# A change to a kernel

A Trainium2 kernel in raw Bass. Each change is traced through the code before it is run; then its result is given, and at the end why.

## The inputs

From the reference program:

~~~python
D_MODEL = 1024
BATCH = 1
SEQ = 256
DEPTH = 1
HEAD_DIM = 64
DIL_GROUPS = ((128, 1), (512, 4), (2048, 16))
N_DIL_GROUPS = 3
DIL_HEADS = 4
MOBA_HEADS = 8
MOBA_BLOCK = 256
MOBA_TOPK = 3
MOBA_Q_CHUNK = 16
N_SELF_HEADS = N_DIL_GROUPS * DIL_HEADS + MOBA_HEADS
REL_BUCKETS = 32
REL_MAX_DIST = 2048
N_MEM = 256
CROSS_HEADS = 4
CROSS_HEAD_DIM = 128
PEER_HEADS = 8
PEER_N_KEYS = 128
PEER_N_EXPERTS = PEER_N_KEYS * PEER_N_KEYS
PEER_KEY_DIM = 256
PEER_TOPK = 16
PEER_TOKEN_CHUNK = 128
RMS_EPS = 1e-6
NEG_INF = -1e30
DIL_WIDTH = N_DIL_GROUPS * 3 * DIL_HEADS * HEAD_DIM
MOBA_WIDTH = 3 * MOBA_HEADS * HEAD_DIM
GATE_WIDTH = 2 * D_MODEL
IN_COLS = DIL_WIDTH + MOBA_WIDTH + GATE_WIDTH
kernel_name = 'hybrid_dilated_moba_peer_layer'
_drawn_inputs = setup_inputs
def setup_inputs(seed: int = 0) -> dict:
    key = jax.random.key(seed)
    ks = jax.random.split(key, 20)
    f32 = jnp.float32
    D = D_MODEL
    def nrm(k, shape, scale):
        return jax.random.normal(k, shape, f32) * scale
    def gain(k, shape):
        return 1.0 + 0.05 * jax.random.normal(k, shape, f32)
    wa = DIL_HEADS * HEAD_DIM
    wb = MOBA_HEADS * HEAD_DIM
    wc = CROSS_HEADS * CROSS_HEAD_DIM
    return {
        'x': nrm(ks[0], (BATCH, SEQ, D), 1.0),
        'mem': nrm(ks[1], (BATCH, N_MEM, D), 1.0),
        'rel_bias': nrm(ks[2], (REL_BUCKETS, N_SELF_HEADS), 0.5),
        'g_mix': gain(ks[3], (DEPTH, D)),
        'w_in': nrm(ks[4], (DEPTH, D, IN_COLS), D ** -0.5),
        'b_gate': nrm(ks[5], (DEPTH, GATE_WIDTH), 0.02),
        'w_branch_a': nrm(ks[6], (DEPTH, wa, D), wa ** -0.5),
        'w_branch_b': nrm(ks[7], (DEPTH, wb, D), wb ** -0.5),
        'w_out': nrm(ks[8], (DEPTH, D, D), D ** -0.5),
        'g_cross': gain(ks[9], (DEPTH, D)),
        'g_mem': gain(ks[10], (DEPTH, D)),
        'w_q_cross': nrm(ks[11], (DEPTH, D, wc), D ** -0.5),
        'w_kv_cross': nrm(ks[12], (DEPTH, D, 2 * wc), D ** -0.5),
        'w_o_cross': nrm(ks[13], (DEPTH, wc, D), wc ** -0.5),
        'g_ffn': gain(ks[14], (DEPTH, D)),
        'w_q_peer': nrm(ks[15], (DEPTH, D, PEER_HEADS * PEER_KEY_DIM), D ** -0.5),
        'peer_sub_keys': nrm(ks[16], (DEPTH, 2, PEER_N_KEYS, PEER_KEY_DIM // 2), (PEER_KEY_DIM // 2) ** -0.5),
        'peer_u': nrm(ks[17], (DEPTH, PEER_N_EXPERTS, D), D ** -0.5),
        'peer_v': nrm(ks[18], (DEPTH, PEER_N_EXPERTS, D), 0.5),
        'g_final': gain(ks[19], (D,)),
    }
def setup_inputs(seed=0):
    import zlib
    import numpy as np
    out = dict(_drawn_inputs(seed))
    spreads = {}
    factors = {'b_gate': 5.849, 'g_cross': 2.932}
    for name, (base, spread) in spreads.items():
        noise = np.random.default_rng([zlib.crc32(name.encode()), seed]).standard_normal(out[name].shape)
        drawn = base * np.exp(spread * noise) if base else spread * noise
        out[name] = jnp.asarray(drawn.astype(out[name].dtype))
    for name, factor in factors.items():
        out[name] = (out[name] * factor).astype(out[name].dtype)
    return out
~~~

## The kernel

This version passes the check below. Parts that the changes do not touch are left out, as marked.

~~~python
from contextlib import ExitStack
import numpy as np
import concourse.bass as bass
from concourse import mybir
ALU = mybir.AluOpType
ACT = mybir.ActivationFunctionType
AX = mybir.AxisListType
F32 = mybir.dt.float32
F32R = mybir.dt.float32r
U32 = mybir.dt.uint32
P = 128
D = 1024
S = 256
TILES = S // P
CHUNKS = D // P
HEAD_DIM = 64
DIL_HEADS, DIL_GROUPS = 4, 3
MOBA_HEADS = 8
SELF_HEADS = DIL_HEADS * DIL_GROUPS + MOBA_HEADS
SOFTMAXES = DIL_HEADS + MOBA_HEADS
CROSS_HEADS, CROSS_DIM = 4, 128
PEER_HEADS, PEER_KEYS, TOPK = 8, 128, 16
EPS = 1e-6
MASKED = -1e30
LINE = 383
LINE_PAD = 384
LINE_COPIES = 16
LINE_AFTER = "qkv4"
BIAS_BEHIND = [f"qkv{5 + a}" for a in range(P // LINE_COPIES)]
MEM_AFTER = "qkv3"
MEM_NORM_AT = 4
PAIR_ROWS = [(0, 1, 16), (1, 1, 8), (2, 1, 5), (3, 1, 4), (4, 1, 3), (5, 3, 2), (8, 8, 1)]
PAIRS = sum(n * w for _, n, w in PAIR_ROWS)
BEST_ROWS = [(0, 1, 0, 8), (1, 1, 0, 4), (2, 2, 0, 2), (4, 4, 0, 1)]
OTHER_ROWS = [(0, 1, 8, 8), (1, 1, 4, 4), (2, 1, 2, 3), (3, 1, 2, 2), (4, 1, 1, 2), (5, 3, 1, 1), (8, 8, 0, 1)]
BEST_PAIRS = sum(n * w for _, n, _, w in BEST_ROWS)
PANEL = 2048
GATE_ORDER = [0, 1, 2, 5, 6, 7, 3, 4]
PANELS = ([f"qkv{j}" for j in range(15)] + [f"gate{j}" for j in GATE_ORDER]
          + ["branch_a", "branch_b0", "branch_b1", "kv0", "kv1"] + [f"out{j}" for j in range(4)] + ["kv2", "kv3"]
          + [f"qcross{j}" for j in range(2)] + [f"ocross{j}" for j in range(2)]
          + [f"qpeer{j}" for j in range(PEER_HEADS)])
RAW_RING = 2
SPLIT_RING = 3
RING = 8
GROUP = 2
DIAGS = 4
UNITS = TILES * PEER_HEADS
SLOTS = UNITS * TOPK
BUFFERS = 16
SINGLES_FROM = 8
HALVED = 2
OWN_PLACE_OVER = 2
AHEAD = 2
# ... lines 55 to 60 stand in the diff
ROUTE_AT = {}
for part_of_route in (over_slots(1, 0, 10), over_slots(2, 11, 21), over_slots(3, 26, 37), over_slots(4, 38, 50),
                      over_slots(5, 51, 65), over_slots(6, 66, 79)):
    ROUTE_AT.update(part_of_route)
GATES_AT = {13: 1, 25: 2, 42: 3, 56: 4, 70: 5}
SPLIT_LO_AT = {15: 3, 27: 4, 39: 5, 52: 6, 66: 7}
SPLIT_HI_BEHIND = {4: 3, 11: 4, 17: 5, 23: 6, 30: 7}
QUERY_BEHIND = {8: 3, 14: 4, 20: 5, 27: 6, 34: 7}
SOFTMAX_BEHIND = {3: 2, 8: 3, 17: 4, 23: 5, 31: 6, 38: 7}
LAST_SPLIT = PANELS.index("qpeer2")
OWN_PLACE = SPLIT_RING
QUERY_UNITS = PEER_HEADS - QUERIES_FIRST
ALL_FROM = QUERY_UNITS * TOPK
BANKS = 4
IN_Y = ("turn_mem0", "turn_cross0")
WARMING = 8
LOW_CUT = 1024
OVER_ARENA = {"qpeer0": 16384, "qpeer2": 18432, "qkv2": 12800}
LOADED_EARLY = {"qkv2": None, "qpeer0": None, "qpeer2": None, "qpeer5": 6, "qpeer6": 7, "qpeer7": 1}
EARLY_BEHIND = {"out1": "qpeer0", "kv0": "qpeer5", "kv1": "qpeer6", "kv2": "qpeer2", "qpeer4": "qpeer7"}
RAW_LOADED = [name for name in PANELS if name not in LOADED_EARLY]
FIRST_BUFFERS = [0, 5, 8, 2, 3, 4, 9, 10, 11, 12, 13]
JOINS = {52: 6, 68: 7, ALL_FROM + 5: 1, ALL_FROM + 6: 14, ALL_FROM + 7: 15}
def ring_order():
    waiting, user = list(FIRST_BUFFERS), {}
    buffers, before = [], []
    for n in range(ALL_FROM + TOPK):
        b = JOINS[n] if n in JOINS else waiting.pop(0)
        waiting.append(b)
        buffers.append(b)
        before.append(user.get(b))
        user[b] = n
    return buffers, before
BUFFER_OF_SLOT, SLOT_BEFORE = ring_order()
PLACE_OF = {"ocross1": OWN_PLACE, "qpeer0": PANELS.index("qcross0") % SPLIT_RING,
            "qpeer1": PANELS.index("qcross1") % SPLIT_RING}
LAST_PLACE = PANELS.index("ocross0") % SPLIT_RING
PANEL_BEFORE = {"qpeer0": "qcross0", "qpeer1": "qcross1", "qpeer2": "ocross0"}
def split_place(n):
    if PANELS[n] in PLACE_OF:
        return PLACE_OF[PANELS[n]]
    return n % SPLIT_RING if n < LAST_SPLIT else LAST_PLACE
def place_free_behind(n):
    name = PANELS[n]
    if name == "ocross1":
        return "turn_cross3"
    before = PANEL_BEFORE.get(name, PANELS[n - SPLIT_RING if n < LAST_SPLIT else n - 1])
    return last_product_of_panel(before)
def self_softmax_heads(r):
    if r < DIL_HEADS:
        return [g * DIL_HEADS + r for g in range(DIL_GROUPS)]
    return [DIL_HEADS * DIL_GROUPS + r - DIL_HEADS]
def self_slots(r):
    if r < DIL_HEADS:
        return [r * DIL_GROUPS + g for g in range(DIL_GROUPS)]
    return [DIL_HEADS * DIL_GROUPS + r - DIL_HEADS]
GATE_AFTER_SCORES = {0: 0, 1: 1, 3: 2, 5: 5, 7: 6, 9: 7, 11: 3}
# ... lines 118 to 197 left out
PRODUCTS = product_order()
# ... lines 199 to 208 left out
def build(nc, x_in, mem_in, rel_bias, panels, keys_in, experts, gain_cols, gain_rows, ident_in,
          onehot_in, mask_in, iota_in, out):
    with ExitStack() as ctx:
        def sb(name, shape, dt=F32):
            return ctx.enter_context(nc.sbuf_tensor(name, shape, dt))
        def sem(name):
            return ctx.enter_context(nc.semaphore(name))
        line_dram = nc.dram_tensor("line_scratch", [LINE_COPIES, SELF_HEADS, LINE_PAD], F32)
        x = sb("x", [P, TILES, D])
        raw = sb("raw", [P, RAW_RING, PANEL])
        with (nc.sbuf_tensor("w_hi", [P, SPLIT_RING, PANEL], F32R) as w_hi,
              nc.sbuf_tensor("w_lo", [P, SPLIT_RING, PANEL], F32R) as w_lo,
              nc.sbuf_tensor("o_hi", [P, CHUNKS, S], F32R) as o_hi,
              nc.sbuf_tensor("o_lo", [P, CHUNKS, S], F32R) as o_lo):
            pass
        late_ring = sb("late_ring", [P, 2 * SPLIT_RING + 2, 2 * D])
        h_hi = sb("h_hi", [P, CHUNKS, S], F32R)
        h_lo = sb("h_lo", [P, CHUNKS, S], F32R)
        ident = sb("ident", [P, P])
        gains = sb("gains", [P, 48])
        half_b = sb("half_b", [P, 16])
        iota = sb("iota", [P, PAIRS])
        keysT = sb("keysT", [P, 2, PEER_KEYS])
        qpT = sb("qpT", [P, 2, 2, S])
        work = sb("work", [P, TOPK * PAIRS])
        neg_max = sb("neg_max", [P, SOFTMAXES, TILES])
        row_max = sb("row_max", [P, SOFTMAXES, TILES])
        row_sum = sb("row_sum", [P, SOFTMAXES, TILES])
        row_inv = sb("row_inv", [P, SOFTMAXES, TILES])
        c_neg = sb("c_neg", [P, CROSS_HEADS, TILES])
        c_sum = sb("c_sum", [P, CROSS_HEADS, TILES])
        c_inv = sb("c_inv", [P, CROSS_HEADS, TILES])
        sumsq = sb("sumsq", [P, 5, TILES])
        meansq = sb("meansq", [P, 5, TILES])
        root = sb("root", [P, 5, TILES])
        rstd = sb("rstd", [P, 5, TILES])
        spare = sb("spare", [P, 1])
        half_sq = sb("half_sq", [P, 3])
        ffn_sq = sb("ffn_sq", [P, 2 * TILES])
        key_cur = sb("key_cur", [P, 2, PEER_KEYS])
        key_rest = sb("key_rest", [P, 2, PEER_KEYS])
        ranked = sb("ranked", [P, 2, 2, TOPK])
        ranked_i = sb("ranked_i", [P, 2, TOPK], U32)
        pairs = sb("pairs", [P, 2, PAIRS])
        pairs_rest = sb("pairs_rest", [P, PAIRS])
        top = sb("top", [P, TOPK])
        top_at = sb("top_at", [P, TOPK], U32)
        top_atf = sb("top_atf", [P, TOPK])
        expert_f = sb("expert_f", [P, TOPK])
        expert = sb("expert", [P, AHEAD, TOPK], U32)
        neg_top = sb("neg_top", [P, 1])
        top_exp = sb("top_exp", [P, TOPK])
        top_sum = sb("top_sum", [P, 1])
        top_inv = sb("top_inv", [P, 1])
        gate = sb("gate", [P, AHEAD, TOPK])
        dots = sb("dots", [P, TOPK])
        acts = sb("acts", [P, TOPK])
# ... lines 266 to 271 stand in the diff
            pass
        arena = sb("arena", [P, 22528])
        def part(at, *shape):
            n = int(np.prod(shape))
            flat = arena[:, at:at + n]
            if len(shape) == 1:
                return flat
            names = "abc"[:len(shape)]
            return flat.rearrange(f"p ({' '.join(names)}) -> p {' '.join(names)}",
                                  **{k: v for k, v in zip(names, shape)})
        qT = part(0, SELF_HEADS // 2, S)
        kT = part(2560, SELF_HEADS // 2, S)
        vv = part(5120, TILES, SELF_HEADS * HEAD_DIM)
        bias = part(7680, SELF_HEADS, S)
        probs = part(12800, SELF_HEADS, 384)
        gates = part(0, 2 * CHUNKS, S)
        probsT = part(7680, 8, 384)
        line = part(18944, LINE_PAD)
        line_mask = part(19328, LINE_PAD)
        onehot = part(19712, LINE_PAD)
        rel_sb = part(20096, SELF_HEADS)
        keys_rows = part(20160, 2, PEER_KEYS)
        mem_rows = part(20480, TILES, D)
        qcT = part(0, CROSS_HEADS, S)
        c_probs = part(1024, CROSS_HEADS, TILES * S)
        c_probsT = part(3072, 2, TILES * S)
        cross_xn = part(5120, TILES, D)
        ckT = part(9216, CROSS_HEADS, S)
        cV = part(10240, TILES, CROSS_HEADS * CROSS_DIM)
        pick = work[:].rearrange("p (k c) -> p k c", k=TOPK)
        ring = part(0, RING, 2 * D)
        scores = arena[:, 16384:16384 + TILES * PEER_HEADS * 2 * PEER_KEYS]
        h_rows = part(20480, TILES, D)
        g_ffn_row = part(17408, D)
        g_final_row = raw[:, RAW_LOADED.index("qpeer4") % RAW_RING, 0:D]
        LATE = [2 * SPLIT_RING, 2 * SPLIT_RING + 1] + [
            i * SPLIT_RING + j for j in (PLACE_OF["qpeer0"], PLACE_OF["qpeer1"], LAST_PLACE) for i in range(2)]
        def at_buffer(b):
            return ring[:, b, :] if b < RING else late_ring[:, LATE[b - RING], :]
        def buffer_of(u, s):
            first = isinstance(u, int) and u < QUERY_UNITS
            return BUFFER_OF_SLOT[u * TOPK + s if first else ALL_FROM + s]
# ... lines 314 to 319 stand in the diff
        gained = slot(UNITS - 1, 1)[:, 0:512]
        def landed_count(u, s):
            if isinstance(u, int) and u < QUERY_UNITS:
# ... lines 323 to 329 stand in the diff
            place = split_place(n)
            return (own_hi[:], own_lo[:]) if place == OWN_PLACE else (w_hi[:, place, :], w_lo[:, place, :])
        def raw_panel(n):
            name = PANELS[n]
            if name not in LOADED_EARLY:
                return raw[:, RAW_LOADED.index(name) % RAW_RING, :]
            if name in OVER_ARENA:
                return part(OVER_ARENA[name], PANEL)
            return at_buffer(LOADED_EARLY[name])
        ps = ctx.enter_context(nc.psum_tensor("ps", [P, BANKS, 512], F32))
        y = ctx.enter_context(nc.psum_tensor("y", [P, TILES, D], F32))
        first_in = sem("first_in")
        spare_set = sem("spare_set")
        small_in = sem("small_in")
        x_loaded = [sem(f"x_loaded{t}") for t in range(TILES)]
        mem_loaded = sem("mem_loaded")
        panel_in = [sem(f"panel_in{i}") for i in range(RAW_RING)]
        early_in = {name: sem(f"early_in_{name}") for name in LOADED_EARLY}
        w_hi_ready = sem("w_hi_ready")
        w_lo_ready = sem("w_lo_ready")
        high_ready = sem("high_ready")
        line_out = sem("line_out")
        bias_in = sem("bias_in")
        rows_in = sem("rows_in")
        final_row_in = sem("final_row_in")
        product_ready = sem("product_ready")
        taken = {"act": sem("taken_act"), "dve": sem("taken_dve")}
        sumsq_ready = sem("sumsq_ready")
        meansq_ready = sem("meansq_ready")
        root_ready = sem("root_ready")
        rstd_ready = sem("rstd_ready")
        xn_ready = sem("xn_ready")
        half_b_ready = sem("half_b_ready")
        warm_set = sem("warm_set")
        first_low_ready = sem("first_low_ready")
        row_max_ready = sem("row_max_ready")
        neg_max_ready = sem("neg_max_ready")
        exp_ready = sem("exp_ready")
        row_inv_ready = sem("row_inv_ready")
        probs_ready = sem("probs_ready")
        gates_ready = sem("gates_ready")
        gated = sem("gated")
        merged_sum = sem("merged_sum")
        merged_hi = sem("merged_hi")
        merged_ready = sem("merged_ready")
        c_neg_ready = sem("c_neg_ready")
        late_scores_ready = sem("late_scores_ready")
        late_exp_ready = sem("late_exp_ready")
        late_o_out = sem("late_o_out")
        late_o_ready = sem("late_o_ready")
        c_inv_ready = sem("c_inv_ready")
        c_probs_ready = [sem(f"c_probs_ready{t}") for t in range(TILES)]
        ffn_sq_ready = sem("ffn_sq_ready")
        ffn_mean_ready = sem("ffn_mean_ready")
        ffn_root_ready = sem("ffn_root_ready")
        ffn_rstd_ready = sem("ffn_rstd_ready")
        h_rows_ready = sem("h_rows_ready")
        route_step = sem("route_step")
        top_ready = sem("top_ready")
        top_exp_ready = sem("top_exp_ready")
        gate_step = sem("gate_step")
        gate_taken = sem("gate_taken")
        weights_ready = sem("weights_ready")
        experts_ready = sem("experts_ready")
        first_experts_ready = sem("first_experts_ready")
        first_step = sem("first_step")
        rest_step = sem("rest_step")
        slot_in = [sem(f"slot_in{i}") for i in range(BUFFERS)]
        slot_free = sem("slot_free")
        dots_ready = sem("dots_ready")
        acts_ready = sem("acts_ready")
        diag_ready = sem("diag_ready")
        final_ready = sem("final_ready")
        nothing_set = sem("nothing_set")
# ... lines 404 to 409 stand in the diff
        last_act = sem("last_act")
        last_diag = sem("last_diag")
        first_half_summed = sem("first_half_summed")
        half_sq_ready = sem("half_sq_ready")
        first_sq_ready = sem("first_sq_ready")
        last_root_ready = sem("last_root_ready")
        last_rstd_ready = sem("last_rstd_ready")
        scaled_by_gain = sem("scaled_by_gain")
        last_scaled = sem("last_scaled")
        out_done = sem("out_done")
        def bank(name):
            return y[:, 0, 0:512] if name in IN_Y else ps[:, PLACE[name] % BANKS, :]
        gate_now, gate_next = gate[:, 0, :], gate[:, 1, :]
        NORM = {"mix": 0, "mem": 1, "cross": 2, "final": 3}
        FFN = 4
        SMALL = 5
        def gate_pair(j):
            if j in IN_QUERIES:
                return qpT[:, j, :, :]
            return gates[:, 2 * j:2 * j + 2, :]
        def merged(c):
            return gates[:, c:c + 2, :]
        def late_scores(h, n):
            return y[:, 1, h * S:(h + n) * S]
        def late_o(i):
            return c_probs[:, i, 0:S].rearrange("p (k c) -> p k c", k=2)
        def wait_apart(eng, semaphore, value):
            eng.wait_ge(semaphore, value)
            eng.nop(nofuse=True)
        block = ctx.enter_context(nc.Block())
        @block.sync
        def _(sp):
            def load_panel(n):
                i = RAW_LOADED.index(PANELS[n])
                if i >= RAW_RING:
                    sp.wait_ge(w_lo_ready, PANELS.index(RAW_LOADED[i - RAW_RING]) + 1)
                if i == RAW_RING:
                    sp.wait_ge(first_low_ready, 1)
                sp.dma_start(raw_panel(n), panels[n]).then_inc(panel_in[i % RAW_RING], 16)
            for t in range(TILES):
                sp.dma_start(x[:, t, :], x_in[0, t * P:(t + 1) * P, :]).then_inc(x_loaded[t], 16)
            sp.dma_start(ident[:], ident_in).then_inc(first_in, 16)
            sp.dma_start(gains[:], gain_cols).then_inc(first_in, 16)
            load_panel(0)
            load_panel(1)
            sp.dma_start(iota[:], iota_in).then_inc(small_in, 16)
            sp.dma_start(rel_sb[0:rel_bias.shape[0]], rel_bias).then_inc(small_in, 16)
            sp.dma_start(onehot[0:rel_bias.shape[0]], onehot_in).then_inc(small_in, 16)
            sp.dma_start(line_mask[0:SELF_HEADS], mask_in).then_inc(small_in, 16)
            sp.dma_start(keys_rows, keys_in.rearrange("p k c -> k p c")).then_inc(small_in, 16)
            sp.dma_start(raw_panel(PANELS.index("qkv2")), panels[PANELS.index("qkv2")]).then_inc(early_in["qkv2"], 16)
            for n, name in enumerate(PANELS):
                if n < RAW_RING:
                    continue
                if name not in LOADED_EARLY:
                    load_panel(n)
                if name == MEM_AFTER:
# ... lines 467 to 489 left out
        def _(pe):
            def begin(name):
                n = PLACE[name]
                if n >= BANKS and PRODUCTS[n - BANKS][0] not in IN_Y:
                    before = PRODUCTS[n - BANKS][0]
                    pe.wait_ge(taken[TAKER[before]], taken_count(before))
# ... lines 496 to 769 left out
            def use_group(u, t, g):
                pe.wait_ge(diag_ready, u * (TOPK // GROUP) + (g + 1))
                for s in range(g * GROUP, (g + 1) * GROUP):
                    row = slot(u, s)
# ... lines 774 to 778 left out
                    mm.then_inc(slot_free, 1)
# ... lines 780 to 806 left out
            for i in range(QUERY_UNITS * TOPK // GROUP):
# ... lines 808 to 825 left out
            def use_pair(u, t, g):
                wait_apart(pe, diag_ready, u * (TOPK // GROUP) + (g + 1))
                a, b = g * GROUP, g * GROUP + 1
                for half in range(2):
                    cols = slice(half * 512, (half + 1) * 512)
                    down = slice(D + half * 512, D + (half + 1) * 512)
                    for rows in (low_half, high_half):
                        straight = pe.matmul(y[rows, t, cols], diag[rows, a % DIAGS, rows], slot(u, a)[rows, down],
                                             start=False, stop=False, skip_group_check=True)
                    for rows, to in ((low_half, high_half), (high_half, low_half)):
                        across = pe.matmul(ps[to, 2 * t + half, :], diag[rows, b % DIAGS, rows], slot(u, b)[rows, down],
                                           start=False, stop=False, skip_group_check=True)
                straight.then_inc(slot_free, 1)
                across.then_inc(slot_free, 1)
            def sum_crossed(t):
                pe.wait_ge(crossed_out, t + 1)
                for half in range(2):
                    cols = slice(half * 512, (half + 1) * 512)
                    for rows, to in ((low_half, high_half), (high_half, low_half)):
                        mm = pe.matmul(y[to, t, cols], ident[rows, rows], crossed[rows, cols],
# ... lines 846 to 848 left out
            with pe.Fori(QUERY_UNITS, PEER_HEADS) as u:
                for g in range(TOPK // GROUP):
                    use_pair(u, 0, g)
            with pe.Fori(PEER_HEADS, UNITS - 1) as u:
# ... lines 853 to 855 left out
            for g in range(SINGLES_FROM // GROUP):
                use_group(UNITS - 1, 1, g)
                if g == 1:
                    sum_crossed(1)
            for s in range(SINGLES_FROM, TOPK):
# ... lines 861 to 863 left out
                row = slot(UNITS - 1, s)
# ... lines 865 to 870 left out
                mm.then_inc(slot_free, 1)
        @block.scalar
        def _(act):
            split = [0]
            def load_bias(a):
                if a == 0:
                    act.wait_ge(line_out, 16)
                nc.scalar.dma_start(bias[a * LINE_COPIES:(a + 1) * LINE_COPIES, :, :],
                                    bass.AP(line_dram, P - 1 - a * LINE_COPIES,
# ... lines 880 to 901 left out
            def squares(stage, rows):
                n = NORM[stage]
                for t in range(TILES):
                    if stage == "mix":
                        act.wait_ge(x_loaded[t], 16)
                    nc.scalar.activation(y[:, t, :], rows[:, t, :], ACT.Square,
# ... lines 908 to 951 left out
            for r in range(SOFTMAXES):
# ... lines 953 to 956 left out
                for t in range(TILES):
                    pr = probs[:, s0:s0 + n, t * P:t * P + (t + 1) * P]
                    i = nc.scalar.activation(pr, pr, ACT.Exp, bias=neg_max[:, r, t:t + 1],
# ... lines 960 to 1064 left out
            def weigh(u, g):
# ... lines 1066 to 1077 left out
                if not isinstance(u, int) or u or g * GROUP >= DIAGS - GROUP:
                    act.wait_ge(slot_free, u * TOPK + (GROUP * (g + 1) - DIAGS))
# ... lines 1080 to 1123 left out
            for i in range(QUERY_UNITS * TOPK // GROUP):
# ... lines 1125 to 1145 left out
            with act.Fori(QUERY_UNITS, UNITS - AHEAD) as u:
                for g in range(TOPK // GROUP):
                    weigh(u, g)
                    if g == SOFTMAX_AFTER:
                        expert_softmax(u + AHEAD + 1)
            def take_crossed(t):
                act.wait_ge(slot_free, (PEER_HEADS if t == 0 else UNITS - 1) * TOPK)
# ... lines 1153 to 1156 left out
            for g in range(TOPK // GROUP):
                weigh(UNITS - 2, g)
# ... lines 1159 to 1164 left out
            for g in range(SINGLES_FROM // GROUP):
                weigh(UNITS - 1, g)
# ... lines 1167 to 1177 left out
            act.wait_ge(slot_free, UNITS * TOPK)
# ... lines 1179 to 1191 left out
        def _(dve):
# ... lines 1193 to 1206 left out
            def inverse_roots(stage):
                n = NORM[stage]
                dve.wait_ge(sumsq_ready, TILES * (n + 1))
                nc.vector.tensor_scalar(meansq[:, n, :], sumsq[:, n, :], 1.0 / D, EPS, ALU.mult, ALU.add
# ... lines 1211 to 1214 left out
            def normalise(stage, rows, xn):
                inverse_roots(stage)
                for t in range(TILES):
                    i = nc.vector.tensor_scalar(xn[:, t, :], rows[:, t, :], rstd[:, NORM[stage], t:t + 1], None,
                                                ALU.mult)
                i.then_inc(xn_ready, 1)
            def turned(stage, hi, lo, gain):
                for c in range(4):
                    b = take(f"turn_{stage}{c}")
                    dve.wait_ge(high_ready, high_count(f"turn_{stage}{c}"))
                    for k in range(2):
                        n = 2 * c + k
                        i = nc.vector.scalar_tensor_tensor(lo[:, n, :], b[:, k * S:(k + 1) * S],
                                                           gains[:, gain + n:gain + n + 1],
                                                           hi[:, n, :].bitcast(F32), ALU.mult, ALU.subtract)
# ... lines 1230 to 1232 left out
            for t in range(TILES):
                i = nc.vector.tensor_scalar(diag[:, t, :], ident[:], rstd[:, NORM["mix"], t:t + 1], None, ALU.mult)
            i.then_inc(xn_ready, 1)
            nc.vector.tensor_scalar(half_b[:], gains[:, 32:48], 0.5, None, ALU.mult).then_inc(half_b_ready, 1)
            for c in range(2):
                b = take(f"turn_mix{c}")
                for k in range(2):
                    n = CHUNKS + 2 * c + k
                    i = nc.vector.tensor_scalar(h_hi[:, 2 * c + k, :], b[:, k * S:(k + 1) * S], gains[:, n:n + 1],
                                                None, ALU.mult)
# ... lines 1243 to 1262 left out
            for r in range(SOFTMAXES):
                s0, n = self_slots(r)[0], len(self_slots(r))
                for s, head in zip(self_slots(r), self_softmax_heads(r)):
                    b = take(f"score{s}")
                    nc.vector.scalar_tensor_tensor(probs[:, s, 0:P], b[:, 0:P], HEAD_DIM ** -0.5,
                                                   bias[:, head, P:S], ALU.mult, ALU.add)
                    took(nc.vector.scalar_tensor_tensor(probs[:, s, P:3 * P], b[:, P:3 * P], HEAD_DIM ** -0.5,
                                                        bias[:, head, :], ALU.mult, ALU.add))
                dve.wait_ge(taken["dve"], taken_count(f"score{s}"))
                for t in range(TILES):
                    i = nc.vector.tensor_reduce(row_max[:, r, t:t + 1], probs[:, s0:s0 + n, t * P:t * P + (t + 1) * P],
# ... lines 1274 to 1276 left out
                nc.vector.tensor_scalar(neg_max[:, r, :], row_max[:, r, :], -1.0, None, ALU.mult
# ... lines 1278 to 1299 left out
            for c in range(4):
                b = take(f"branchA{c}")
                g = gate_pair(c).rearrange("p a b -> p (a b)")
                took(nc.vector.tensor_tensor(merged(2 * c).rearrange("p a b -> p (a b)"), g, b, ALU.mult))
            pace("branch_b0")
            for c in range(4):
                b = take(f"branchB{c}")
                g = gates[:, CHUNKS + 2 * c:CHUNKS + 2 * c + 2, :].rearrange("p a b -> p (a b)")
                took(nc.vector.tensor_tensor(g, g, b, ALU.mult))
# ... lines 1309 to 1331 left out
            def cross_probs(h, t):
# ... lines 1333 to 1339 left out
                nc.vector.tensor_scalar(pr, pr, c_inv[:, h, t:t + 1], None, ALU.mult
# ... lines 1341 to 1359 left out
            def gained_half(t, half):
                cols = slice(half * 512, (half + 1) * 512)
                take(f"ocross{half}_{t}")
                took(nc.vector.tensor_tensor(h_rows[:, t, cols], y[:, t, cols], g_ffn_row[:, cols], ALU.mult))
# ... lines 1364 to 1393 left out
            def route_step_of(u, k):
                if k == 0:
                    if isinstance(u, int) and u < PEER_HEADS:
                        dve.wait_ge(taken["act"], taken_count(f"key_score{u}_0" if u < QUERIES_FIRST
                                                              else f"key_score{u}"))
                    nc.vector.tensor_copy(key_cur[:].rearrange("p a b -> p (a b)"),
                                          scores[:, bass.ds(u * 2 * PEER_KEYS, 2 * PEER_KEYS)]
# ... lines 1401 to 1421 left out
                elif k == 5:
                    after_step(u, 5)
                    nc.vector.tensor_scalar(ranked[:, 1, 0, :], ranked_i[:, 0, :], float(PEER_KEYS), None, ALU.mult)
                    nc.vector.tensor_copy(ranked[:, 1, 1, :], ranked_i[:, 1, :]).then_inc(route_step, 1)
                elif k == 6:
                    after_step(u, 6)
                    at = 0
                    for row, rows, width in PAIR_ROWS:
                        o = pairs[:, :, at:at + rows * width].rearrange("p a (r w) -> p a r w", w=width)
                        first = ranked[:, :, 0, row:row + rows].unsqueeze(3).to_broadcast([P, 2, rows, width])
                        second = ranked[:, :, 1, 0:width].unsqueeze(2).to_broadcast([P, 2, rows, width])
                        i = nc.vector.tensor_tensor(o, first, second, ALU.add)
                        at += rows * width
# ... lines 1435 to 1441 left out
                elif k == 9:
                    after_step(u, 9)
                    nc.vector.max(top[:, 8:16], pairs_rest[:])
                    nc.vector.tensor_scalar(neg_top[:], top[:, 0:1], -1.0, None, ALU.mult).then_inc(route_step, 1)
# ... lines 1446 to 1457 left out
                elif k == 13:
                    after_step(u, 12)
                    nc.vector.tensor_tensor(pick[:], pick[:],
                                            pairs[:, 1, :].unsqueeze(1).to_broadcast([P, TOPK, PAIRS]), ALU.mult
# ... lines 1462 to 1465 left out
                elif k == 15:
                    after_step(u, 14)
                    flat = expert[:].rearrange("p a b -> p (a b)")
                    nc.vector.tensor_copy(flat[:, bass.ds((u % AHEAD) * TOPK, TOPK)], expert_f[:]
                                          ).then_inc(experts_ready, 1)
            now = scores[:, 0:2 * PEER_KEYS].rearrange("p (a k) -> p a k", a=2)
            best, rest = slice(0, TOPK // 2), slice(TOPK // 2, TOPK)
            def pair_sums(rows_of, at):
                for row, rows, col, width in rows_of:
                    o = pairs[:, :, at:at + rows * width].rearrange("p a (r w) -> p a r w", w=width)
                    first = ranked[:, :, 0, row:row + rows].unsqueeze(3).to_broadcast([P, 2, rows, width])
                    second = ranked[:, :, 1, col:col + width].unsqueeze(2).to_broadcast([P, 2, rows, width])
                    i = nc.vector.tensor_tensor(o, first, second, ALU.add)
                    at += rows * width
# ... lines 1480 to 1484 left out
            def times_pairs(picks, n):
                shape = [P, TOPK // 2, n]
                return nc.vector.tensor_tensor(pick[:, picks, 0:n], pick[:, picks, 0:n],
                                               pairs[:, 1, 0:n].unsqueeze(1).to_broadcast(shape), ALU.mult)
            def key_values(picks):
                nc.vector.tensor_scalar(ranked[:, 1, 0, picks], ranked_i[:, 0, picks], float(PEER_KEYS), None,
                                        ALU.mult)
                return nc.vector.tensor_copy(ranked[:, 1, 1, picks], ranked_i[:, 1, picks])
            def route_best():
# ... lines 1494 to 1517 left out
                nc.vector.tensor_copy(expert[:, 0, best], expert_f[:, best]).then_inc(first_experts_ready, 1)
            def route_others():
# ... lines 1520 to 1539 left out
                nc.vector.tensor_scalar(neg_top[:], top[:, 0:1], -1.0, None, ALU.mult).then_inc(rest_step, 1)
# ... lines 1541 to 1551 left out
                nc.vector.tensor_copy(expert[:, 0, rest], expert_f[:, rest]).then_inc(experts_ready, 1)
            def gate_weights(u):
# ... lines 1554 to 1556 left out
                if not isinstance(u, int) or u:
                    dve.wait_ge(gate_taken, u)
                nc.vector.tensor_scalar(gate_next, top_exp[:], top_inv[:, 0:1], None, ALU.mult
                                        ).then_inc(gate_step, 1)
            def dot(u, t, s):
                dve.wait_ge(slot_in[buffer_of(u, s)], landed_count(u, s))
                row = slot(u, s)[:, 0:D]
                i = nc.vector.tensor_tensor_reduce(row, row, h_rows[:, t, :], 1.0, 0.0, ALU.mult,
                                                   ALU.add, dots[:, s:s + 1])
                if isinstance(u, int) and u == UNITS - 1 and s >= SINGLES_FROM:
# ... lines 1567 to 1569 left out
            def last_weight_diag(s):
                dve.wait_ge(last_act, s - SINGLES_FROM + 1)
                dve.wait_ge(slot_free, (UNITS - 1) * TOPK + s - DIAGS + 1)
                nc.vector.tensor_scalar(diag[:, s % DIAGS, :], ident[:], acts[:, s:s + 1], gate_now[:, s:s + 1],
                                        ALU.mult, ALU.mult).then_inc(last_diag, 1)
            def use_unit(u, t, routed=True):
                for s in range(TOPK):
# ... lines 1577 to 1579 left out
                    if routed:
                        route_step_of(u + AHEAD, s)
# ... lines 1582 to 1589 left out
            for n in range(QUERY_UNITS * TOPK):
# ... lines 1591 to 1599 left out
            with dve.Fori(QUERY_UNITS, PEER_HEADS) as u:
                use_unit(u, 0)
            dve.wait_ge(h_rows_ready, 2)
            with dve.Fori(PEER_HEADS, UNITS - AHEAD) as u:
                use_unit(u, 1)
            for half in range(2):
                nc.vector.tensor_scalar(last_rows_f[:, half, :], expert_f[:, TOPK - HALVED:], 2.0, float(half),
                                        ALU.mult, ALU.add).then_inc(last_rows_step, 1)
# ... lines 1608 to 1610 left out
            use_unit(UNITS - 2, 1, routed=False)
            def finish(t):
                n = NORM["final"]
                dve.wait_ge(sumsq_ready, TILES * n + t + 1)
                nc.vector.tensor_scalar(meansq[:, n, t:t + 1], sumsq[:, n, t:t + 1], 1.0 / D, EPS, ALU.mult, ALU.add
# ... lines 1616 to 1619 left out
                for half in range(2):
                    cols = slice(half * 512, (half + 1) * 512)
                    nc.vector.scalar_tensor_tensor(x[:, t, cols], y[:, t, cols], rstd[:, n, t:t + 1],
                                                   g_final_row[:, cols], ALU.mult, ALU.mult
                                                   ).then_inc(final_ready, 1)
            dve.wait_ge(final_row_in, 16)
            for s in range(TOPK):
                dot(UNITS - 1, 1, s)
                if s == 5:
                    finish(0)
                if s == SINGLES_FROM:
                    dve.wait_ge(gate_taken, UNITS)
# ... lines 1632 to 1637 left out
            nc.vector.tensor_tensor(gained, y[:, 1, 0:512], g_final_row[:, 0:512], ALU.mult
# ... lines 1639 to 1642 left out
            nc.vector.scalar_tensor_tensor(x[:, 1, 512:D], y[:, 1, 512:D], rstd[:, n, 1:2], g_final_row[:, 512:D],
                                           ALU.mult, ALU.mult).then_inc(final_ready, 1)
        @block.gpsimd
        def _(pool):
# ... lines 1647 to 1652 left out
            for r in range(SOFTMAXES):
                pool.wait_ge(row_inv_ready, r + 1)
                s0, n = self_slots(r)[0], len(self_slots(r))
                for t in range(TILES):
                    pr = probs[:, s0:s0 + n, t * P:t * P + (t + 1) * P]
                    i = nc.gpsimd.tensor_scalar(pr, pr, row_inv[:, r, t:t + 1], None, ALU.mult)
                i.then_inc(probs_ready, 1)
            for j in range(8):
                pool.wait_ge(taken["act"], taken_count(f"gate{j}"))
                g = gate_pair(j)
                nc.gpsimd.tensor_scalar(g, g, 0.5, 0.5, ALU.mult, ALU.add).then_inc(gates_ready, 1)
            for c in range(4):
                pool.wait_ge(taken["dve"], taken_count(f"branchB{c}"))
                m = merged(2 * c)
                nc.gpsimd.tensor_tensor(m, m, gates[:, CHUNKS + 2 * c:CHUNKS + 2 * c + 2, :], ALU.add
                                        ).then_inc(merged_sum, 1)
            for c in range(4):
                pool.wait_ge(merged_hi, c + 1)
                nc.gpsimd.tensor_tensor(o_lo[:, 2 * c:2 * c + 2, :], merged(2 * c),
                                        o_hi[:, 2 * c:2 * c + 2, :].bitcast(F32), ALU.subtract
                                        ).then_inc(merged_ready, 1)
            for i in range(2):
                pool.wait_ge(taken["act"], taken_count(f"cross_o{i}_1"))
                pool.wait_ge(late_o_out, i + 1)
                nc.gpsimd.tensor_tensor(o_lo[:, 2 * i:2 * i + 2, P:S], late_o(i),
                                        o_hi[:, 2 * i:2 * i + 2, P:S].bitcast(F32), ALU.subtract
                                        ).then_inc(late_o_ready, 1)
            def issue(u, s, parity):
                nc.gpsimd.indirect_dma_start(
                    out=slot(u, s), out_offset=None, in_=experts,
                    in_offset=bass.IndirectOffsetOnAxis(ap=expert[:, parity, s:s + 1], axis=0),
                ).then_inc(slot_in[buffer_of(u, s)], 16)
            for u in range(QUERY_UNITS):
                for s in range(TOPK):
                    n = u * TOPK + s
                    if n == 0:
                        pool.wait_ge(late_o_ready, 2)
                        pool.wait_ge(first_experts_ready, 1)
                    elif s == (TOPK // 2 if u == 0 else 0):
                        pool.wait_ge(experts_ready, u + 1)
                    if n == OWN_PLACE_OVER:
                        pool.wait_ge(product_ready, PLACE["ocross1_1"] + 1)
                    if n == FIRST_BUFFERS.index(10):
                        pool.wait_ge(product_ready, PLACE["qpeer0_1"] + 1)
                    if n == FIRST_BUFFERS.index(12):
                        pool.wait_ge(product_ready, PLACE["qpeer1_1"] + 1)
                    if n in JOINS:
                        early = [name for name in LOADED_EARLY if LOADED_EARLY[name] == JOINS[n]][0]
                        pool.wait_ge(w_lo_ready, PANELS.index(early) + 1)
                    if SLOT_BEFORE[n] is not None:
                        wait_apart(pool, slot_free, SLOT_BEFORE[n] + 1)
                    issue(u, s, u % AHEAD)
            def issue_half(i, half, landed):
                nc.gpsimd.indirect_dma_start(
                    out=slot(UNITS - 1, TOPK - HALVED + i)[:, half * D:(half + 1) * D], out_offset=None,
                    in_=experts.rearrange("e (h d) -> (e h) d", h=2),
                    in_offset=bass.IndirectOffsetOnAxis(ap=last_rows[:, half, i:i + 1], axis=0),
                ).then_inc(landed, 16)
            def gather_unit(u, parity, joins=(), last=TOPK):
                pool.wait_ge(experts_ready, u + 1)
                for s in range(last):
                    n = ALL_FROM + s
                    if n in joins:
                        pool.wait_ge(product_ready, PLACE[f"qpeer{PEER_HEADS - 1}"] + 1)
                    elif joins and n < min(joins):
                        wait_apart(pool, slot_free, SLOT_BEFORE[n] + 1)
# ... lines 1719 to 1729 stand in the diff
                s = TOPK - HALVED + i
                wait_apart(pool, slot_free, (UNITS - 1) * TOPK + (s + 1 - BUFFERS))
                issue_half(i, 0, slot_in[buffer_of(UNITS - 1, s)])
            for i in range(HALVED):
                issue_half(i, 1, last_down_in[i])
VALUE_PANELS = {2, 5, 8, 13, 14}
def copy_kv(copy, j, b, ckT, cV):
    if j < 2:
        return copy(ckT[:, 2 * j:2 * j + 2, :].rearrange("p a b -> p (a b)"), b)
    return copy(cV[:, :, (j - 2) * S:(j - 1) * S], b.rearrange("p (t c) -> p t c", t=TILES))
def copy_qkv(copy, j, b, qT, kT, vv):
    if j < 9:
        kind, four = j % 3, j // 3
    else:
        kind, four = (j - 9) // 2, 3 + (j - 9) % 2
    if kind == 2:
        return copy(vv[:, :, four * S:(four + 1) * S], b.rearrange("p (t c) -> p t c", t=TILES))
    dst = (qT, kT)[kind]
    return copy(dst[:, 2 * four:2 * four + 2, :].rearrange("p a b -> p (a b)"), b)
def self_o_high(copy, r, b, o_hi):
    lo = HEAD_DIM * (r % 2)
    return copy(o_hi[lo:lo + HEAD_DIM, r // 2, :], b[lo:lo + HEAD_DIM, 0:S])
def self_o_low(tensor_tensor, r, b, o_hi, o_lo):
    lo = HEAD_DIM * (r % 2)
    return tensor_tensor(o_lo[lo:lo + HEAD_DIM, r // 2, :], b[lo:lo + HEAD_DIM, 0:S],
                         o_hi[lo:lo + HEAD_DIM, r // 2, :].bitcast(F32), ALU.subtract)
def distance_buckets():
    n = np.arange(S)
    nf = np.maximum(n, 1).astype(np.float32)
    large = 16 + (np.log(nf / np.float32(16)) / np.float32(np.log(128.0)) * np.float32(16)).astype(np.int32)
    return np.where(n < 16, n, np.minimum(large, 31))
def shape_constants():
    bucket = distance_buckets()
    onehot = np.zeros((32, LINE_PAD), np.float32)
    mask = np.full((SELF_HEADS, LINE_PAD), MASKED, np.float32)
    for at in range(LINE):
        dist = S - 1 - at
        if dist < 0:
            continue
        onehot[bucket[dist], at] = 1.0
        for head in range(SELF_HEADS):
            group = head // DIL_HEADS
            seen = (dist <= 128, dist % 4 == 0, dist % 16 == 0)[group] if group < DIL_GROUPS else True
            if seen:
                mask[head, at] = 0.0
    iota = np.broadcast_to(np.arange(PAIRS, dtype=np.float32), (P, PAIRS)).copy()
    return np.eye(P, dtype=np.float32), onehot, mask, iota
def column_panels(w, width=256):
    k, n = w.shape
    return w.reshape(k // P, P, n // width, width).transpose(2, 1, 0, 3).reshape(n // width, P, k // P * width)
def kernel(**inputs):
    import concourse.bacc as bacc
    from concourse.bass_utils import run_bass_kernel_spmd
    a = {k: np.asarray(v) for k, v in inputs.items()}
    w_in = a["w_in"][0]
    kv = column_panels(a["w_kv_cross"][0])
    panels = np.ascontiguousarray(np.concatenate([
# ... lines 1787 to 1791 left out
    gain_cols = np.concatenate([a[g].reshape(-1, P).T for g in ("g_mem", "g_mix", "g_cross", "g_ffn", "b_gate")], axis=1)
    ident, onehot, mask, iota = shape_constants()
    arrays = {
        "x": a["x"], "mem": a["mem"], "rel_bias": a["rel_bias"], "panels": panels, "keys": a["peer_sub_keys"][0],
        "experts": np.concatenate([a["peer_u"][0], a["peer_v"][0]], axis=1),
# ... lines 1797 to 1808 left out
~~~

## The check

Each version is built for the chip and then run in the instruction-level simulator with its race detector on. The run must end, and the outputs must be finite and agree with the reference within bounds. A version can fail by a data race, a semaphore race, a deadlock, NaN or inf, wrong values, a read of memory that it has not written, or a refusal by the build. The simulator fills memory that was never written with NaN and refuses most reads of bytes that still belong to an earlier tile.

## Change 1, to the kernel above

~~~diff
--- before.py
+++ after.py
@@ -55,6 +55,8 @@
 SOFTMAX_AFTER = 6
 QUERIES_FIRST = 3
 GATES_AT_SLOT = 5
+TWICE_UNIT = 14
+LOWER_EXPERTS = PEER_KEYS * PEER_KEYS // 2
 def over_slots(unit, first, last):
     n = last - first + 1
     return {first + i: [(unit, k) for k in range(16 * i // n, 16 * (i + 1) // n)] for i in range(n)}
@@ -266,6 +268,8 @@
         diag = sb("diag", [P, DIAGS, P])
         last_rows_f = sb("last_rows_f", [P, 2, HALVED])
         last_rows = sb("last_rows", [P, 2, HALVED], U32)
+        upper_f = sb("upper_f", [P, TOPK])
+        upper = sb("upper", [P, TOPK], U32)
         with (nc.sbuf_tensor("arena_below", [P, 5120], F32),
               nc.sbuf_tensor("own_hi", [P, PANEL], F32R) as own_hi,
               nc.sbuf_tensor("own_lo", [P, PANEL], F32R) as own_lo):
@@ -314,6 +318,7 @@
         def slot(u, s):
             return at_buffer(buffer_of(u, s))
         low_half, high_half = slice(0, P // 2), slice(P // 2, P)
+        spare_rows = neg_max[:].rearrange("p a b -> p (a b)")[:, 0:TOPK]
         unused_raw = raw[:, (RAW_LOADED.index("qpeer4") + 1) % RAW_RING, :]
         crossed, nothing = unused_raw[:, 0:D], unused_raw[:, D:D + P]
         last_squares = slot(UNITS - 1, 0)[:, 0:D]
@@ -323,7 +328,8 @@
                 n = u * TOPK + s
                 return 16 * BUFFER_OF_SLOT[:n + 1].count(BUFFER_OF_SLOT[n])
             before = BUFFER_OF_SLOT[:ALL_FROM].count(BUFFER_OF_SLOT[ALL_FROM + s])
-            return u * 16 + 16 * (before - QUERY_UNITS + 1)
+            twice = 16 if isinstance(u, int) and u >= TWICE_UNIT else 0
+            return u * 16 + 16 * (before - QUERY_UNITS + 1) + twice
         def query_rows(h, t):
             return qpT[:, h % 2, :, (1 - t) * P:(2 - t) * P]
         def split_parts(n):
@@ -404,6 +410,7 @@
         crossed_out = sem("crossed_out")
         crossed_summed = sem("crossed_summed")
         last_rows_step = sem("last_rows_step")
+        upper_step = sem("upper_step")
         last_rows_ready = sem("last_rows_ready")
         last_down_in = [sem(f"last_down_in{i}") for i in range(HALVED)]
         last_dot = sem("last_dot")
@@ -1719,11 +1726,33 @@
                     else:
                         wait_apart(pool, slot_free, u * TOPK + (s + 1 - BUFFERS))
                     issue(u, s, parity)
+            def issue_within(u, s, rows, last_row):
+                nc.gpsimd.indirect_dma_start(
+                    out=slot(u, s), out_offset=None, in_=experts,
+                    in_offset=bass.IndirectOffsetOnAxis(ap=rows[:, s:s + 1], axis=0),
+                    bounds_check=last_row, oob_is_err=False,
+                ).then_inc(slot_in[buffer_of(u, s)], 16)
+            def gather_unit_twice(u, parity):
+                pool.wait_ge(experts_ready, u + 1)
+                rows = expert[:, parity, :]
+                nc.gpsimd.tensor_copy(upper_f[:], rows).then_inc(upper_step, 1)
+                pool.wait_ge(upper_step, 1)
+                nc.gpsimd.tensor_scalar(spare_rows, upper_f[:], float(LOWER_EXPERTS),
+                                        float(2 * LOWER_EXPERTS), ALU.is_lt, ALU.mult).then_inc(upper_step, 1)
+                pool.wait_ge(upper_step, 2)
+                nc.gpsimd.tensor_tensor(upper_f[:], upper_f[:], spare_rows, ALU.add).then_inc(upper_step, 1)
+                pool.wait_ge(upper_step, 3)
+                nc.gpsimd.tensor_copy(upper[:], upper_f[:]).then_inc(upper_step, 1)
+                pool.wait_ge(upper_step, 4)
+                for s in range(TOPK):
+                    wait_apart(pool, slot_free, u * TOPK + (s + 1 - BUFFERS))
+                    issue_within(u, s, rows, LOWER_EXPERTS - 1)
+                    issue_within(u, s, upper, 2 * LOWER_EXPERTS - 1)
             gather_unit(QUERY_UNITS, QUERY_UNITS % AHEAD, [n for n in JOINS if n >= ALL_FROM])
             with pool.Fori(QUERY_UNITS + 1, UNITS - AHEAD, AHEAD) as u:
                 for k in range(AHEAD):
                     gather_unit(u + k, (QUERY_UNITS + 1 + k) % AHEAD)
-            gather_unit(UNITS - 2, UNITS % AHEAD)
+            gather_unit_twice(UNITS - 2, UNITS % AHEAD)
             gather_unit(UNITS - 1, (UNITS - 1) % AHEAD, last=TOPK - HALVED)
             pool.wait_ge(last_rows_ready, 1)
             for i in range(HALVED):
~~~

### Trace

**1. The diff, in order.**
- Constants: `TWICE_UNIT = 14`, and `LOWER_EXPERTS = 128*128//2 = 8192`.
- SBUF: `upper_f` and `upper`, each [P, 16], 64 bytes per partition.
- `spare_rows`: a view of the first 16 of `neg_max`'s 24 columns.
- `landed_count`: adds 16 for an int `u >= 14`.
- Semaphore `upper_step`.
- Pool: `issue_within` (bounded gather), `gather_unit_twice` (four Pool operations, then two gathers per slot), called for unit 14 in place of `gather_unit`.

**2. Space.** Bytes per partition, by the printed declarations:
- `x` 8192, `raw` 16384, `late_ring` 65536, `h_hi` and `h_lo` 16384: 106496.
- `ident`, `gains`, `half_b`, `iota` 968; `keysT`, `qpT`, `work` 8320: 115784.
- Four row statistics 384, cross statistics 96, norm statistics 160, `spare`, `half_sq`, `ffn_sq` 32: 116456.
- `key_cur`, `key_rest` 2048; `ranked`, `ranked_i`, `pairs`, `pairs_rest` 984: 119488.
- `top` to `acts` 716; `diag` 2048; `last_rows_f` and `last_rows` 32: 122284.
- `arena` 90112: 212396.

The Trainium skill's SBUF page leaves about 208 KiB, 212992 bytes. With 128 more the sum is 212524, so 468 bytes remain. Rounding each tensor to 32 bytes adds about 340 and still fits. The scoped `own_hi`/`own_lo` lie at 20480 to 36864 bytes past the arena's start; they and the arena start move together.

**3. Do the indices split the experts exactly?** `upper_f` takes the integer row. `is_lt 8192` then `mult 16384` gives 16384 for a lower row and 0 otherwise. Row 0 becomes 16384, row 8191 becomes 24575, row 8192 stays 8192 and row 16383 stays 16383. All are exact in fp32. The first gather admits rows up to 8191, the second up to 16383. If the bound is inclusive and an out-of-bounds index is skipped, each partition receives exactly one row. The code's arguments `bounds_check=last_row, oob_is_err=False` express that intent; the Trainium skill does not say what the skipped row does.

**4. Are the Pool operations legal and ordered?** All operands are in SBUF, fp32 or uint32, and no PSUM is touched. Each step increments `upper_step`, and the waits are 1, 2, 3, 4 before the next step or the gather. Every increment comes from one chain, so each value has a single meaning. The last wait, `pool.wait_ge(upper_step, 4)`, precedes the first gather that reads `upper`.

**5. Who else touches `neg_max`?** DVE wrote it for the self-attention softmaxes, and ACT read it as the bias of `ACT.Exp`. Pool's early loop waits `row_inv_ready, r + 1` for all twelve softmaxes. The row sum comes from that exponential, and the inverse follows it on DVE, although the deciding wait is left out. Pool later waits `experts_ready, 15`, long after. No printed later reader names `neg_max`. This reuse closes.

**6. Does another unit overwrite the index rows?** Unit 14 uses parity `UNITS % AHEAD = 0`. Unit 15 routes to parity 1, and no unit 16 is routed, because the last routing loop ends at u = 13 and routes `u + AHEAD` = 15. `pool.wait_ge(experts_ready, 15)` comes before both the copy and the gathers.

**7. Do the landing counts agree?** `QUERY_UNITS = 5`, `ALL_FROM = 80`. For a buffer used `before` times in slots 0 to 79, unit 5 expects `80 + 16*(before - 4) = 16*(before + 1)`. Unit 13 in the Fori expects `208 + 16*(before - 4)`. Unit 14 formerly expected `224 + 16*(before - 4)`; now 240 plus the same term. Two gathers post 32 over unit 13, giving 208 + 32 = 240. Unit 15 expects 240 + 16 = 256 plus the term, and one more gather posts that 16. The last two slots use `issue_half(i, 0, ...)` on the same semaphore, also one increment of 16, and the second halves use `last_down_in`. Both `use_unit(UNITS - 2, ...)` and `dot(UNITS - 1, ...)` pass ints, so the addition applies. The Fori units are below 14 and stay unchanged.

**8. Can the shared semaphore pass early?** The DMA page warns that a wait for part of a shared count can be met by another DMA's increments. Here the waited value is the full sum of both gathers. Before they are issued, `wait_apart(pool, slot_free, 14*16 + (s + 1 - 16))` asks 209 for s = 0 and 224 for s = 15. Each means unit 13 released that slot, whose dot had already waited for its own landing. No partial value is awaited, so this count is sound. Pool does not wait on anything the second gather blocks, so no cycle appears.

**9. What orders the two gathers into one slot?** For s = 0 the lines are:

`issue_within(u, s, rows, LOWER_EXPERTS - 1)`
`issue_within(u, s, upper, 2 * LOWER_EXPERTS - 1)`

Both name `out=slot(u, s)`, the same [128, 2048] buffer, 8192 bytes in every partition. Between them there is no wait: the `wait_apart` stands before the pair, and the semaphore increments are only awaited by DVE later. Being on one Pool queue does not order them: the DMA page says that an earlier descriptor is guaranteed to have finished reading but not writing, and that the ordering is the completion semaphore. The same holds for s = 7 and s = 15.

Is the overlap real? By step 3 the index values leave disjoint partitions, so on actual bytes the writes would not meet. But that disjointness exists only in the data of `expert` and `upper`. The instructions' destination patterns are identical, and a detector that orders accesses by operand pattern sees two unordered writes to all 128 partitions. No printed line separates them by address. The existing half gathers differ: `issue_half` writes disjoint column ranges.

**10. Remaining places.** After the pair, the in-place dot and the PE reads follow the 32-count wait, so no reader sees one half alone. Bytes skipped by one gather are filled by the other, and an old buffer is fully initialised. Unit 15's gathers wait for `slot_free` of unit 14, so they come behind both landings.

**11. Weighing.** Indices, counts, space and reuse all hold. The one open hazard is the pair of unordered writes with the same destination pattern, for all 16 slots of unit 14 on every schedule. Whether it is reported depends on whether accesses are recorded by pattern or by rows truly written. By pattern it is a data race, met at the second gather of slot 0; by rows the version would pass. A report of the race is the likelier forecast, with a pass a substantial possibility.

Verdict before the run: it fails with a data race (chance of passing: 42 in 100).

### Result

The version was refused by the build.

~~~text
AssertionError: ran out of SBUF while allocating tensor arena (dt.float32[128, 22528]); need 90112B, have 90080B (base=139264, top=229344)
  line 1835, in kernel: build(nc, *args, out)
  line 277, in build: arena = sb("arena", [P, 22528])
  line 215, in sb: return ctx.enter_context(nc.sbuf_tensor(name, shape, dt))
~~~

## Trying a fix

The message concerns `arena`: it needs 90112 bytes, and 229344 - 139264 leaves 90080, so 32 are missing. Change 1 set this off with `upper_f` and `upper`, 64 bytes each and 128 together; without them 96 bytes were spare. Step 2 counted 122284 + 128 below the arena and 340 of rounding, leaving 128 of its assumed 212992. The allocator's own limits are 160 bytes tighter than that estimate, hence the 32 missing. A repair must free at least 32 bytes per partition. `row_max` has 24 fp32 columns and, in the printed lines, serves only the self-attention softmaxes on DVE, long before `experts_ready` reaches 15. Sixteen of its columns can hold `upper_f`, as `neg_max` already holds `spare_rows`. Narrowing the arena would break its layout.

~~~diff
--- before.py
+++ after.py
@@ -269,5 +269,5 @@
         last_rows_f = sb("last_rows_f", [P, 2, HALVED])
         last_rows = sb("last_rows", [P, 2, HALVED], U32)
-        upper_f = sb("upper_f", [P, TOPK])
+        upper_f = row_max[:].rearrange("p a b -> p (a b)")[:, 0:TOPK]
         upper = sb("upper", [P, TOPK], U32)
         with (nc.sbuf_tensor("arena_below", [P, 5120], F32),
~~~

The view saves 64 bytes, so the arena should fit with 32 to spare. `row_max` and `neg_max` are separate tensors, so `upper_f` and `spare_rows` do not overlap; a late reader of `row_max` in a left-out line is unlikely. The larger risk is hidden behind the refusal: the two gathers into each slot of unit 14 have no wait between them, and may be reported as a data race if skipped rows count as written. Chance of passing: 52 in 100.

The patched version failed with a data race.

~~~text
RaceCondition: Single-core race (core 0)
WRITE(late_ring) without proper synchronization with prior op WRITE(late_ring) that updates slot_in13 to 256, but this WRITE only waited on slot_in13 >= 240. Both are SDMA packets (numbered per (queue, engine) ring, over the whole run, in the order their producers registered them): prior is packets on SWDGE queue 0 (qPoolDynamic) engines 0,1,2,3,4,5,6,7,8,9,10,11,12,13,14,15 (#224 on engine 0); current is packets on SWDGE queue 0 (qPoolDynamic) engines 0,1,2,3,4,5,6,7,8,9,10,11,12,13,14,15 (#225 on engine 0): same ring (engine 0), but no packet from #224 up to (not including) #225 carries DMB  [cut]
[cut]
~~~

### A second try, on top of the first

The first fault is gone: the arena now fits, and the race that the refusal hid shows. It is the pair of step 9. Buffer 13 serves slot 80, which is `s = 0` of unit 14, and occurs six times in slots 0 to 79. Before unit 14 its semaphore therefore stands at 240; the first gather raises it to 256 and the second to 272. Counted from zero, packets #224 and #225 on engine 0 fit those two gathers after 224 earlier ones. The second waited only for 240. One ring does not order a write after an earlier write. The rest of the message is cut. A repair has to wait for the first landing between the two, in every slot: `landed_count(u, s) - 16`. `issue_half` writes separate columns and needs nothing.

~~~diff
--- before.py
+++ after.py
@@ -1748,4 +1748,5 @@
                     wait_apart(pool, slot_free, u * TOPK + (s + 1 - BUFFERS))
                     issue_within(u, s, rows, LOWER_EXPERTS - 1)
+                    wait_apart(pool, slot_in[buffer_of(u, s)], landed_count(u, s) - 16)
                     issue_within(u, s, upper, 2 * LOWER_EXPERTS - 1)
             gather_unit(QUERY_UNITS, QUERY_UNITS % AHEAD, [n for n in JOINS if n >= ALL_FROM])
~~~

For slot 0 the new wait asks 272 - 16 = 256, the full count of the first gather, so the second write is ordered after it. The second gather's increments come after that wait, and DVE still waits for 272, so no count becomes ambiguous. The first gather needs nothing from the second, so no deadlock follows. What remains is whether skipped rows are left untouched and still give the full increment; that is likely. Chance of passing: 87 in 100.

The patched version passed the check.

The passing run confirms the space and the order together, and the race report had already shown the arena fitting with `row_max` shared. Neither shows whether the two gathers' bytes would meet; the patched version was not run on a chip. The wait removes the fault that the check reported; if a skipped row writes nothing, step 3's rows are disjoint and a chip would not need it. It gives up the overlap within each pair and, standing in Pool's order, also holds back the next slot's first gather.

## Why change 1 failed

The deciding rule comes from the first message: base plus need must not exceed the allocator's top. Before the change, 96 free bytes protected the arena.

The race has a rule of its own: two DMA writes that the check takes to meet on the same bytes need an order between them, and one ring does not order a write after an earlier write; here a wait for the first one's full completion count gives that order. Before the change, `gather_unit` issued one gather per slot, behind `slot_free`.

On a chip. The build refuses this version, so no program exists and nothing reaches a chip.

The trace in hindsight. Step 2 went wrong. Its raw sum and its 340 bytes of rounding recount correctly and leave 128 bytes, yet the step closed with "still fits" and treated the page's approximate 208 KiB as an exact ceiling. The real top lies 32 below 224 KiB, and the real base 128 above the step's rounded 122752 plus a 16384 carveout. A remainder no larger than the change's own growth called for an open finding. Step 11's "space" verdict falls with it, and so does its claim of one open hazard.

Step 9 found the second fault and was borne out once the arena fitted: the check took the pair as two unordered writes, as step 11 thought likelier. The verdict of a data race missed only what stopped the version first. The patched version has the missing wait in every slot of unit 14.

To carry over. When a change adds SBUF tensors to a kernel whose rounded total lies so near an approximate limit that the margin may be smaller than the error of the estimate, do not close the space check as a fit. Look for dead tensors that could hold the new data, as `row_max` does here.
